# A change to a kernel

A Trainium2 kernel in raw Bass. Each change is traced through the code before it is run; then its result is given, and at the end why.

## The inputs

From the reference program:

~~~python
D_MODEL = 1024
BATCH = 1
SEQ = 256
DEPTH = 4
N_MIXERS = 3
N_A = (DEPTH + 2) // 3
N_B = (DEPTH + 1) // 3
N_C = DEPTH // 3
ATTN_GROUPS = ((128, 1), (512, 4), (2048, 16))
N_GROUPS = len(ATTN_GROUPS)
HEADS_PER_GROUP = 16
HEAD_DIM = 64
ROT_DIM = HEAD_DIM // 4
ROPE_THETA = 500000.0
QKV_WIDTH = 3 * N_GROUPS * HEADS_PER_GROUP * HEAD_DIM
ATTN_OUT_WIDTH = HEADS_PER_GROUP * HEAD_DIM
SC_WIDTH = 3
CONF_CONV_WIDTH = 31
FFN_DIM = 2816
FFN_CONV_WIDTH = 3
EPS_RMS = 1e-6
EPS_LN = 1e-5
NEG_INF = -1e30
DEPTH_2 = 1
N_META = 16
A_HEADS = 4
A_DK = 64
A_DV = 2 * A_DK
B_HEADS = 4
B_DQ = 128
B_DC = 256
B_DV = 128
IDX_HEADS = 8
IDX_DIM = 64
IDX_TOPK_MAX = 256
REL_BUCKETS = 32
REL_MAX_DIST = 128
N_BIAS_HEADS = A_HEADS + B_HEADS
D_FF = 2816
Q_BLOCK = 128
EPS = 1e-6
A_SCALE = A_DK ** -0.5
B_SCALE = B_DC ** -0.5
N_IN = sum(IN_SIZES)
IN_SPLITS = [int(v) for v in np.cumsum(IN_SIZES)[:-1]]
D_MIX = A_HEADS * A_DV + B_HEADS * B_DV
_drawn_inputs = setup_inputs
def setup_inputs(seed=0):
    out = dict(first_inputs(seed))
    for name, value in second_inputs(seed + 1).items():
        if name != "x":
            out[name + "_2"] = value
    return out
def setup_inputs(seed=0):
    import zlib
    import numpy as np
    out = dict(_drawn_inputs(seed))
    spreads = {}
    factors = {'cc_b_pw1': 7.819,
     'cc_b_dw': 3.794,
     'cc_ln_b': 7.971,
     'cc_b_pw2': 4.695,
     'rel_bias_2': 5.611,
     'ffn1_norm_2': 8.0,
     'mix_norm_2': 7.46,
     'a_q_norm_2': 8.0,
     'a_k_norm_2': 8.0,
     'a_lambda_q2_2': 26.448,
     'a_lambda_k2_2': 22.84,
     'a_subln_2': 200.0,
     'b_kv_norm_2': 8.0,
     'b_q_norm_2': 8.0,
     'ffn2_norm_2': 23.109,
     'a_lambda_q1_2': 8.0,
     'a_lambda_k1_2': 8.0}
    for name, (base, spread) in spreads.items():
        noise = np.random.default_rng([zlib.crc32(name.encode()), seed]).standard_normal(out[name].shape)
        drawn = base * np.exp(spread * noise) if base else spread * noise
        out[name] = __import__('jax').numpy.asarray(drawn.astype(out[name].dtype))
    for name, factor in factors.items():
        out[name] = (out[name] * factor).astype(out[name].dtype)
    return out
~~~

## The kernel

This version passes the check below. Parts that the changes do not touch are left out, as marked.

~~~python
import math
from contextlib import ExitStack
import numpy as np
import concourse.bass as bass
from concourse import mybir
F32 = mybir.dt.float32
F32R = mybir.dt.float32r
BF16 = mybir.dt.bfloat16
I32 = mybir.dt.int32
ALU = mybir.AluOpType
ACT = mybir.ActivationFunctionType
AX = mybir.AxisListType.X
P = 128
SEQ = 256
META = 16
TW = SEQ + META
D = 1024
KD = D // P
FF = 2816
KF = FF // P
# ... lines 21 to 28 left out
HEADS = 16
HD = 64
UNIT = SEQ + 2 * HD
N_BIAS = 8
BUCKETS = 32
SKEW = 400
# ... lines 35 to 45 left out
C_MASK = C_CAUSAL + TW
C_END = C_MASK + 1024
def constants():
# ... lines 49 to 69 left out
    for par in range(2):
        at = C_MASK + par * 512
# ... lines 72 to 85 left out
    def __init__(self, kind, n, kts, src, c0=META, w=SEQ, gain=0, bias=None, scale=1.0, layer=0, no=0):
        self.kind, self.n, self.kts, self.src = kind, n, kts, src
        self.spb = len(kts)
        self.c0, self.w = c0, w
        self.gain, self.bias, self.scale, self.layer, self.no = gain, bias, scale, layer, no
        self.s0, self.off, self.base, self.before, self.prev, self.nxt = 0, 0, {}, None, None, None
# ... lines 92 to 115 left out
def build(nc, A, out):
    col, at = {}, 0
# ... lines 118 to 124 left out
    phases = []
# ... lines 126 to 142 left out
        kind = l % 3
# ... lines 144 to 185 left out
    count = dict(t=0, da=2, db=2, mid=0, pre=0, post=0, tok=0, chn=0, hid=0, hh=0, fm=2, fs=2, tap=0, sc=0)
    previous = None
    streams = []
    for ph in phases:
        ph.s0 = s
        ph.off = int(ph.ko and previous is None and count["post"] > 0)
        ph.base = dict(count)
        ph.before = previous
# ... lines 194 to 208 left out
        ph.follows = None
        if ph.kind in ("add", "postnorm"):
# ... lines 211 to 215 left out
        if ph.kind in ("ffn_in", "swiglu"):
# ... lines 217 to 222 left out
        if ph.kind in ("attention", "sc_b", "cc_mid"):
            count["hid"] += KD
        if ph.kind in ("sc_b", "cc_mid"):
            count["hh"] += KD
        if ph.kind in ("ffn_in", "cc_in", "swiglu", "sc_b"):
            count["sc"] += 4 * ph.n
    norm = None
    for ph, after in zip(phases, phases[1:]):
        ph.follows, after.prior, ph.next = after.kind, ph, after
    for ph in phases:
        norm = ph if ph.kind == "prenorm" else norm
        ph.norm = norm
# ... lines 235 to 238 left out
    for prev, ph in zip(streams, streams[1:]):
        prev.nxt, ph.prev = ph, prev
    final = Phase("end", 0, [], None)
    final.base, final.before = count, previous
    n_par_loads = par_loads()
    with ExitStack() as ctx:
        def sb(name, shape, dt=F32):
            return ctx.enter_context(nc.sbuf_tensor(name, shape, dt))
        def sem(name):
            return ctx.enter_context(nc.semaphore(name))
# ... lines 249 to 251 left out
        rpre = sb("rpre", [P, TW])
# ... lines 253 to 255 left out
        base = nc.sbuf_base
        where = [base]
        def region(nbytes):
            at = where[0]
            where[0] += -(-nbytes // 32) * 32
            return at
        TILE = TW * 4
        R_A = region(2 * KD * TILE)
        R_M = region(2 * KD * TILE)
        R_H = region(2 * KF * TILE)
        R_Q = region(48 * SEQ * 4)
# ... lines 267 to 269 left out
        a_hi = put("a_hi", [P, KD, TW], R_A, F32R)
        a_lo = put("a_lo", [P, KD, TW], R_A + KD * TILE, F32R)
# ... lines 272 to 305 left out
        skew_stage = put("skew_stage", [N_BIAS, SKEW], R_Q + 14 * D + D // 2)
# ... lines 307 to 315 left out
        iw_row = put("iw_row", [P, SEQ], o2 + 8 * SEQ * 4 + 3072 + 6144 + 8192)
# ... lines 317 to 354 left out
        ps = ctx.enter_context(nc.psum_tensor("ps", [P, 8, 512], F32))
# ... lines 356 to 359 left out
        tile_done, drained_a, drained_b = sem("tile_done"), sem("drained_a"), sem("drained_b")
        x_landed, ident_landed, const_landed = sem("x_landed"), sem("ident_landed"), sem("const_landed")
        hot_landed = sem("hot_landed")
        h_first = sem("h_first")
        raw_first = sem("raw_first")
        par_landed, par_landed_pool = sem("par_landed"), sem("par_landed_pool")
        pos_landed, lam_landed, rel_landed = sem("pos_landed"), sem("lam_landed"), sem("rel_landed")
        consts_cast, par_turned, par_ready = sem("consts_cast"), sem("par_turned"), sem("par_ready")
        start_set, chain, lam_exp, cc_silu = sem("start_set"), sem("chain"), sem("lam_exp"), sem("cc_silu")
        rel_done, skew_ready, skew_stored, bias_landed = (
            sem("rel_done"), sem("skew_ready"), sem("skew_stored"), sem("bias_landed"))
        trig_ready, lprod_ready, lam_done = sem("trig_ready"), sem("lprod_ready"), sem("lam_done")
        arg_ready = sem("arg_ready")
        sq_ready, sum_done, std_ready, rpre_ready, ahi_ready, a_ready = (
            sem("sq_ready"), sem("sum_done"), sem("std_ready"), sem("rpre_ready"), sem("ahi_ready"), sem("a_ready"))
        h_ready, osq_ready, obias_ready, hT_ready = sem("h_ready"), sem("osq_ready"), sem("obias_ready"), sem("hT_ready")
        scaled, rcol_done, rcol_ready = sem("scaled"), sem("rcol_done"), sem("rcol_ready")
# ... lines 377 to 394 left out
        iw_ready, iw_turned, iw_copied = sem("iw_ready"), sem("iw_turned"), sem("iw_copied")
# ... lines 396 to 398 left out
        ik_landed, ik_cast, ik_lo, va_turned, va_copied = (
            sem("ik_landed"), sem("ik_cast"), sem("ik_lo"), sem("va_turned"), sem("va_copied"))
# ... lines 401 to 410 left out
        gn_sq, gn_sum, gn_std, gn_out = sem("gn_sq"), sem("gn_sum"), sem("gn_std"), sem("gn_out")
        ix_done, ix_relu, ix_used = sem("ix_done"), sem("ix_relu"), sem("ix_used")
# ... lines 413 to 419 stand in the diff
                body(0, False)
            if n > lo + 1:
                with eng.Fori(lo, n - 1) as i:
                    body(i, False)
            body(n - 1, True)
        def slot_free(eng, ph, i, j):
# ... lines 426 to 428 left out
            if ph.off and isinstance(i, int) and (i, j) in ((0, 1), (1, 0)):
                eng.wait_ge(tile_done, ph.base["t"] - 2 * j)
                return
            if ph.kind == "out" and j >= 2:
                eng.wait_ge(mid_used, ph.base["mid"] + j - 1)
# ... lines 434 to 440 stand in the diff
            elif j == 0 and ph.spb == 2:
                eng.wait_ge(tile_done, i * 4 + (ph.base["t"] - 2))
            elif j == 0:
                eng.wait_ge(mid_used, i * 4 + ph.base["mid"])
            elif j == 4:
                eng.wait_ge(tile_done, i * 4 + (ph.base["t"] + 2))
            else:
                eng.wait_ge(mid_used, i * 4 + (ph.base["mid"] + {2: 1, 3: 2, 5: 3}[j]))
        def slab_after_two(ph):
            return (ph, 1, 0) if ph.n > 1 else (ph.nxt, 0, 0)
        def first_column(ph, i):
            return META if ph.kind == "z" or ph.kind == "heads" and i % 2 == 0 else 0
        def first_slab_from(ph):
            return {"attention": 1, "cc_mid": 1, "sc_b": 3, "ffn_in": 6}[ph.prior.kind]
        def row_max(dve, no, n, x):
            u0, at = 2 * HEADS * no, 2 * (n % 3) + x
# ... lines 457 to 459 left out
            dve.tensor_tensor_reduce(prob[:, at, 0:UNIT], ps[:, 4 + 2 * (n % 2) + x, 0:UNIT],
                                     maskb[:, (n % 2) * 512:(n % 2) * 512 + UNIT], -1.0, 3.0e38, ALU.add, ALU.min,
                                     nmax[:, at:at + 1]).then_inc(max_ready, 1)
        def row_exp(act, no, n, x):
            at = 2 * (n % 3) + x
            act.wait_ge(max_ready, 2 * HEADS * no + 2 * n + x + 1)
            act.activation(prob[:, at, 0:UNIT], prob[:, at, 0:UNIT], ACT.Exp, scale=-1.0, bias=nmax[:, at:at + 1],
                           accum_out=rsum[:, at:at + 1]).then_inc(exp_ready, 1)
        def normalise(dve, no, n, x):
            at, u = 2 * (n % 3) + x, 2 * HEADS * no + 2 * n + x + 1
            dve.wait_ge(exp_ready, u)
            dve.reciprocal(rinv[:, at:at + 1], rsum[:, at:at + 1]).then_inc(rinv_ready, 1)
            dve.wait_ge(rinv_ready, u)
            dve.tensor_scalar(prob[:, at, 0:UNIT], prob[:, at, 0:UNIT], rinv[:, at:at + 1], None, ALU.mult
# ... lines 474 to 484 left out
        def h_wait(eng, ph, k):
            b = ph.before
            if k % 4 < 2:
                eng.wait_ge(drained_a, b.base["da"] + 2 * (k // 4) + k % 2 + 1)
            else:
                eng.wait_ge(drained_b, b.base["db"] + 2 * (k // 4) + k % 2 + 1)
# ... lines 491 to 515 left out
        ik_hi, ik_low = (put(f"ik_{part}", [P, KD, 72], R_H + (KF + KD + 9) * TILE + at * 2304, F32R)
# ... lines 517 to 545 left out
        def head_constants(dve, link):
# ... lines 547 to 549 left out
            dve.tensor_copy(spread8[:].rearrange("p t (m d) -> p (t m) d", m=2),
                            ident[0:8, 0:8].rearrange("p (n a) -> p n a", a=1).to_broadcast([8, 8, HD]))
# ... lines 552 to 556 left out
        def head_sums(pe, t):
            g, c = t // 4, head_from[t]
            pe.wait_ge(gn_sq, 3 + t)
            if t == 0:
                pe.wait_ge(drained_b, index_ready)
# ... lines 562 to 587 left out
            dve.wait_ge(head_spread, t + 1)
            dve.scalar_tensor_tensor(out=z[:, t, c:], in0=z[:, t, c:], scalar=head_gain[t], in1=ps[:, HEAD_BANK[t], 0:TW - c],
                                     op0=ALU.mult, op1=ALU.mult).then_inc(gn_out, 1)
        attn = [n for n, ph in enumerate(phases) if ph.kind == "attention"][0]
        rel_phase = phases[attn + 1]
        last_qk = [ph for ph in phases if ph.kind == "qk"][-1]
        rel_gap = [ph for ph in phases[attn:] if ph.kind == "postnorm"][0]
        def rel_sums(pe, ph):
            if ph is rel_gap:
                pe.wait_ge(rel_landed, 16)
                pe.wait_ge(hot_landed, 16)
                pe.matmul(ps[0:N_BIAS, 2, 0:SKEW - 1], relb, hot[:, 0:SKEW - 1], start=True, stop=True).then_inc(rel_done, 1)
        def rel_copies(act, ph):
            if ph is rel_gap:
# ... lines 602 to 610 stand in the diff
            act.activation(warm[:, loaded[0]:loaded[0] + 1], ident[:, 0:1], func)
        def unit(n):
            return (n % 8) // 4, n % 4
        SEL_STEPS = 2 + 2 * (TOPK // 8)
        SCORE_BANK = [4, 0, 2]
        B_heads = [ph for ph in phases if ph.kind == "heads"][0].base
        index_ready = B_heads["db"]
        def index_weights(pe):
            pe.wait_ge(iw_ready, 1)
            for q in range(2):
                mm = pe.transpose(ps[:, 7, 8 * q:8 * q + 8], iw_row[HD:HD + 8, q * P:(q + 1) * P], ident[HD:HD + 8, HD:HD + 8])
            mm.then_inc(iw_turned, 1)
        def index_scores(pe, n):
            q, head = n // 8, n % 8
            if n == 0:
                pe.wait_ge(drained_b, index_ready)
# ... lines 627 to 631 left out
            pe.matmul(ps[:, 6 + n % 2, 0:KEYS[q]], z[rows, 12 + head // 2, META + q * P:META + (q + 1) * P],
# ... lines 633 to 650 left out
        def select(dve, step):
            for q in range(2):
# ... lines 653 to 658 left out
                if step == 0:
                    dve.wait_ge(bias_landed, 32)
# ... lines 661 to 668 left out
        def latent_query(pe, n, B):
# ... lines 670 to 677 left out
            else:
                pe.wait_ge(drained_b, B["db"] + 4 + t - 2 + 1)
# ... lines 680 to 703 left out
        def turn_values(pe, head, B):
# ... lines 705 to 709 left out
            else:
                pe.wait_ge(drained_b, B["db"] + 7 + head - 2)
# ... lines 712 to 722 left out
        def mix_scores(pe, n):
            q, head = unit(n)
            w, bank = KEYS[q], SCORE_BANK[n % 3]
            if n == 0:
                pe.wait_ge(bias_landed, 32)
# ... lines 728 to 775 left out
        def turned_copy(eng, n):
            q, _ = unit(n)
            eng.wait_ge(t2_done, n + 1)
            if n >= 2:
                eng.wait_ge(o2_done, n - 1)
# ... lines 781 to 883 left out
        def mix2_tensor(pe, B):
# ... lines 885 to 919 left out
            pe.wait_ge(drained_b, B["db"])
# ... lines 921 to 933 left out
        def load_params(eng, share, landed):
            row, n = 0, 0
            for name, rows in param_rows():
# ... lines 937 to 951 left out
                for dst, piece in pieces:
                    if n % 2 == share:
                        eng.dma_start(dst, piece).then_inc(landed, 16)
# ... lines 955 to 957 left out
        def _(sp):
# ... lines 959 to 974 left out
            for ph in phases:
                if not ph.n:
                    continue
                if ph.kind == "ckv":
                    sp.wait_ge(tile_done, ph.prev.base["t"])
# ... lines 980 to 984 left out
                def load(i, j):
                    src = ph.src(i, j)
                    sp.wait_ge(lo_ready, i * ph.spb + (ph.slab(j) - 1))
# ... lines 988 to 994 left out
                if ph.kind == "out":
                    if ph.bias is not None:
                        sp.wait_ge(h_ready, 4 * ph.base["post"])
                        sp.dma_start(b_row[:], ph.bias.to_broadcast([P, D])).then_inc(bias_row_landed, 16)
                    for j in range(ph.spb):
                        load(0, j)
                        if j == first_slab_from(ph):
                            sp.wait_ge(tile_done, ph.base["t"])
# ... lines 1003 to 1006 left out
                    sp.dma_start(g_row[:], ph.gain.to_broadcast([P, D])).then_inc(gain_landed, 16)
# ... lines 1008 to 1027 left out
        def _(act):
            g0 = A["mix_norm_pre"].rearrange("a d -> (a d)").rearrange("(r p) -> r p", p=P)
            act.dma_start(gain0_stage[:], g0[0:KD, :]).then_inc(ident_landed, 16)
            act.dma_start(pos_i[:], A["positions"].to_broadcast([P, SEQ])).then_inc(pos_landed, 16)
# ... lines 1032 to 1050 left out
            def split_hi(ph, i, j):
                act.wait_ge(raw_landed[ph.slot(j)], (i * (ph.spb // 2) + (ph.slab(j) // 2 + 1)) * 16)
# ... lines 1053 to 1062 left out
            def split_ahead(ph, i, is_last):
                if not is_last:
                    split_hi(ph, i + 1, 0)
                elif ph.nxt is not None:
                    split_hi(ph.nxt, 0, ph.nxt.off)
# ... lines 1068 to 1077 left out
            for ph in phases:
                B = ph.base
                if ph.kind == "prenorm" and ph.before is None:
# ... lines 1081 to 1107 left out
                    if w == TW:
                        act.wait_ge(meta_landed, 16)
                        act.activation(square_out[0:META].rearrange("p a c -> p (a c)"), m_stage[:], ACT.Square, accum_out=hsum[0:META, 4:5]
                                       ).then_inc(hsq_ready, 1)
                        act.wait_ge(hsq_ready, 1)
                        act.activation(hstd[0:META, 2:3], hsum[0:META, 4:5], ACT.Sqrt, bias=eps_rms[0:META], scale=1.0 / D
# ... lines 1114 to 1120 left out
                    act.copy(rpre[:, 0:w], ps[:, 7, 0:w]).then_inc(row_ready, 1)
                    if not ph.dense.off:
                        first_casts()
                elif ph.kind == "prenorm":
                    n, c0, w = B["pre"], ph.c0, ph.w
                    for k in range(KD):
                        h_wait(act, ph, k)
                        g = par[:, ph.gain + k:ph.gain + k + 1]
                        act.activation(a_hi[:, k, 0:w], h[:, k, c0:c0 + w], ACT.Copy, scale=g).then_inc(ahi_ready, 1)
# ... lines 1130 to 1132 left out
                    act.wait_ge(sum_done, B["chn"] + 1)
                    act.activation(std[:, 0:w], ps[:, 7, 0:w], ACT.Sqrt, bias=eps_rms, scale=1.0 / D
                                   ).then_inc(std_ready, 1)
                    if ph.follows in TABLES:
                        load_table(act, TABLES[ph.follows])
                elif ph.kind == "z":
                    act.wait_ge(skew_stored, 16)
                    act.wait_ge(ik_landed, 16)
                    act.copy(ik_hi[:], raw_ik[:]).then_inc(ik_cast, 1)
                elif ph.kind == "qk":
                    def body(i, is_last):
                        split_second(ph, i)
                        ahead(ph, i, is_last)
                    bodies(act, ph.n, body, ko=True)
                elif ph.kind == "v":
# ... lines 1148 to 1151 left out
                    for i in range(ph.n):
# ... lines 1153 to 1158 left out
                        split_ahead(ph, i, i == ph.n - 1)
                        for t in range(2):
                            act.wait_ge(tile_done, i * 4 + (B["t"] + t + 3))
                            drained = (drained_a, drained_b)[t]
# ... lines 1163 to 1167 left out
                            for u in range(2):
                                rows = slice(u * HD, (u + 1) * HD)
                                to = rows if group == 1 else slice((1 - u) * HD, (2 - u) * HD)
                                at = i * 512 + (u + 1 - group) * D
                                mm = act.activation(v_tok[t][to, at:at + 512], ps[rows, bank, :], ACT.Copy,
# ... lines 1173 to 1191 left out
                elif ph.kind == "out":
                    q0 = 4 * B["post"]
                    def square(n):
                        act.wait_ge(tile_done, B["t"] + n + 1)
# ... lines 1196 to 1252 left out
                elif ph.kind in ("swiglu", "cc_in"):
                    w = ph.w
                    def body(i, is_last):
                        split_second(ph, i)
                        for j in range(2):
                            act.wait_ge(scaled, i * 4 + (B["sc"] + j + 1))
                            act.wait_ge(drained_b, i * 2 + (B["db"] + j - 1))
# ... lines 1260 to 1262 left out
                            else:
                                act.activation(sg[:, j, 0:w], src, ACT.Sigmoid,
                                               bias=par[:, bass.ds(i * 2 + (col["cc_b_pw1"] + KD + j), 1)]
# ... lines 1266 to 1273 left out
                elif ph.kind == "sc_b":
                    def body(i, is_last):
                        split_hi(ph, i, 1)
                        for j in range(4):
                            if j == 2:
                                split_ahead(ph, i, is_last)
                            sem_j = drained_a if j < 2 else drained_b
# ... lines 1281 to 1284 left out
                elif ph.kind == "cc_mid":
# ... lines 1286 to 1301 left out
                    for k in range(KD):
                        act.wait_ge(cc_back, k + 1)
                        act.activation(work[:, k, 0:SEQ], ps[:, (0, 2, 1, 3)[k % 4], 0:SEQ], ACT.Silu,
                                       scale=par[:, col["cc_ln_g"] + k:col["cc_ln_g"] + k + 1],
                                       bias=par[:, col["cc_ln_b"] + k:col["cc_ln_b"] + k + 1]).then_inc(cc_silu, 1)
# ... lines 1307 to 1313 stand in the diff
                    split_ahead(ph, 0, True)
                    for f in range(2):
                        act.wait_ge(drained_a, B["da"] + f + 1)
                        latent_squares(act, f)
                elif ph.kind == "heads":
                    for m in range(4 * ph.n):
                        if m % 4 == 0:
                            split_hi(ph, m // 4, 1)
                        elif m % 4 == 2 and m < 14:
                            split_ahead(ph, m // 4, False)
# ... lines 1324 to 1332 left out
                        if 2 <= m <= 9:
# ... lines 1334 to 1336 left out
                            else:
                                act.wait_ge(drained_b, B["db"] + 2 * (t // 4) + t % 2 + 1)
# ... lines 1339 to 1344 left out
                        if m == 14:
                            for k in range(3):
                                value_copy(act, k)
                            split_ahead(ph, m // 4, True)
# ... lines 1349 to 1358 left out
        def _(dve):
# ... lines 1360 to 1374 left out
            dve.memset(mark[:, 1:2], 0.0).then_inc(drained_b, 2)
# ... lines 1376 to 1417 left out
            def split_lo(ph, i, j):
# ... lines 1419 to 1424 left out
                dve.wait_ge(hi_ready, i * ph.spb + (ph.slab(j) + 1))
# ... lines 1426 to 1437 left out
            def split_ahead(ph, i, is_last):
                if not is_last:
                    split_lo(ph, i + 1, 0)
                elif ph.nxt is not None and ph.nxt.off:
                    split_low_half(ph.nxt, 0)
                elif ph.nxt is not None:
                    split_lo(ph.nxt, 0, 0)
# ... lines 1445 to 1461 left out
            def scale_in_place(ph, i, j, w):
                dve.wait_ge(tile_done, i * 4 + (ph.base["t"] + j + 1))
                tile = ps[:, j, 0:w]
                dve.tensor_tensor(tile, tile, rpre[:, 0:w], ALU.mult).then_inc(scaled, 1)
            def rope(ph, i, j, part):
                n = i * 4 + (4 * ph.n * ph.no + j + 1)
                dve.wait_ge(tile_done, i * 4 + (ph.base["t"] + j + 1))
                dve.wait_ge(rope_ready, n)
                dve.tensor_tensor(rope_sin[:, j, :], ps[:, j, 0:SEQ], rope_tab[:, 2 * part + 1, :], ALU.mult).then_inc(rope_in, 1)
                dve.tensor_tensor(rope_cos[:, j, :], ps[:, j, 0:SEQ], rope_tab[:, 2 * part, :], ALU.mult
                                  ).then_inc(drained_a if j < 2 else drained_b, 1)
# ... lines 1473 to 1486 left out
            def residual_first(post):
                dve.wait_ge(out_gained, 4 * post + 2)
                for at, end in ((0, P), (P, 512)):
                    op = dve.scalar_tensor_tensor(out=h_chunk(1)[:, at:end], in0=gained[1][:, at:end], scalar=orstd[:, 1:2],
                                                  in1=h_chunk(1)[:, at:end], op0=ALU.mult, op1=ALU.add)
                    op.then_inc(h_ready if at else h_first, 1)
            for ph in phases:
                B = ph.base
                if ph.kind == "prenorm":
                    n, w = B["pre"], ph.w
                    def moments(c):
                        at = 12 * (c % 2) + 6 * (c // 2)
                        dve.bn_stats(hstat[:, at:at + 6], h_chunk(c)).then_inc(hst_ready, 1)
# ... lines 1500 to 1558 left out
                    if ph.before is None:
                        if w == TW:
                            dve.wait_ge(hstd_ready, B["tok"] + 2)
                            link(dve.reciprocal(rtok[0:META, 2:3], hstd[0:META, 2:3]))
                            op = dve.tensor_scalar(spread[0:META, 2, 0:META], ident[0:META, 0:META], rtok[0:META, 2:3], None,
# ... lines 1564 to 1566 left out
                    else:
                        split_lo(*slab_after_two(ph.dense))
                        dve.wait_ge(std_ready, B["chn"] + 1)
                        dve.reciprocal(rpre[:, 0:w], std[:, 0:w]).then_inc(rpre_ready, 1)
                        dve.wait_ge(rpre_ready, B["chn"] + 1)
                elif ph.kind == "postnorm":
# ... lines 1573 to 1581 left out
                elif ph.kind == "v":
                    if not ph.no:
                        first_small()
                    with dve.Fori(0, ph.n - 1) as i:
                        split_lo(ph, i, 1)
                        split_ahead(ph, i, False)
# ... lines 1588 to 1590 left out
                            row_max(dve, ph.no, n, x)
                    for x in range(2):
                        normalise(dve, ph.no, 0, x)
# ... lines 1594 to 1608 stand in the diff
                        dve.wait_ge(tile_done, B["t"] + m + 1)
                        o = z[:, m, lo:TW] if m < 12 else work[:, m - 12, :]
                        dve.tensor_tensor(o, ps[:, m % 4, lo:TW], rpre[:, lo:TW], ALU.mult
                                          ).then_inc(drained_a if m % 4 < 2 else drained_b, 1)
                    for m in range(4 * ph.n):
# ... lines 1614 to 1623 left out
                        elif m % 4 == 2 and m < 14:
                            split_ahead(ph, m // 4, False)
# ... lines 1626 to 1637 left out
                        if m == 14:
                            split_ahead(ph, m // 4, True)
# ... lines 1640 to 1645 left out
                elif ph.kind == "qk":
                    dve.wait_ge(tables_ready, 1)
                    for part in range(2):
                        dve.tensor_tensor(rope_tab[:, 2 * part, :], trc[:, part, :], rpre[:, 0:SEQ], ALU.mult)
                        last = dve.tensor_tensor(rope_tab[:, 2 * part + 1, :], trs[:, part, :], rpre[:, 0:SEQ], ALU.mult)
                    link(last)
                    if ph is last_qk:
                        dve.wait_ge(skew_stored, 16)
                    def body(i, is_last, part):
                        split_second(ph, i)
                        for j in range(4):
                            if j == 2:
                                ahead(ph, i, is_last)
# ... lines 1659 to 1665 left out
                elif ph.kind == "z":
                    head_constants(dve, link)
                    dve.wait_ge(ik_cast, 1)
                    dve.tensor_tensor(ik_low[:], raw_ik[:], ik_hi[:].bitcast(F32), ALU.subtract).then_inc(ik_lo, 1)
                    for j in range(4):
                        dve.wait_ge(tile_done, B["t"] + j + 1)
                        dve.tensor_tensor(z[:, 12 + j, META:TW], ps[:, j, META:TW], rpre[:, META:TW], ALU.mult
                                          ).then_inc(drained_a if j < 2 else drained_b, 1)
                elif ph.kind == "out":
                    for j in range(1, ph.spb):
# ... lines 1676 to 1682 left out
                    split_ahead(ph, 0, True)
                elif ph.kind == "add":
# ... lines 1685 to 1687 left out
                    def add(i, j):
                        dve.wait_ge(tile_done, i * 4 + (B["t"] + j + 1))
                        o = h[:, bass.ds(i * 4 + j, 1), ph.c0:ph.c0 + w].rearrange("p a t -> p (a t)")
                        dve.scalar_tensor_tensor(out=o, in0=ps[:, 4 + j, 0:w], scalar=ph.scale, in1=o, op0=ALU.mult,
                                                 op1=ALU.add).then_inc(drained_a if j < 2 else drained_b, 1)
                    def body(i, is_last):
                        split_lo(ph, i, 1)
                        if ph.spb == 6:
# ... lines 1696 to 1699 left out
                        if ph.spb == 6:
# ... lines 1701 to 1725 left out
                elif ph.kind == "ffn_in":
                    taps = col["ffn_w_conv"] + ph.layer * 3 * 2 * KF
                    def tap(i, j, back):
                        g = par[:, bass.ds(i * 2 + (taps + (2 - back) * 2 * KF + (j % 2) + (j // 2) * KF), 1)]
                        return dve.scalar_tensor_tensor(out=cv[:, j, back:SEQ], in0=ps[:, j, 0:SEQ - back],
                                                        scalar=g, in1=cv[:, j, back:SEQ], op0=ALU.mult, op1=ALU.add)
                    def conv(i, js):
# ... lines 1733 to 1735 left out
                        for j in js:
                            dve.wait_ge(tap_mid, i * 4 + (B["tap"] + j + 1))
                            tap(i, j, 2).then_inc(drained_a if j < 2 else drained_b, 1)
# ... lines 1739 to 1746 left out
                        conv(i, (2, 3))
                    bodies(dve, ph.n, body, ko=True)
                elif ph.kind in ("swiglu", "cc_in"):
                    w = ph.w
                    if ph.kind == "cc_in":
                        dve.wait_ge(skew_stored, 16)
                        dve.memset(gpad[:, :, 0:PAD], 0.0).then_inc(pad_set, 1)
                        dve.wait_ge(pad_set, 1)
                    def body(i, is_last):
                        split_second(ph, i)
                        scale_in_place(ph, i, 0, w)
                        scale_in_place(ph, i, 1, w)
                        ahead(ph, i, is_last)
                        for j in range(2):
                            dve.wait_ge(drained_a, i * 2 + (B["da"] + j + 1))
                            if ph.kind == "swiglu":
                                dve.tensor_tensor(sg[:, j, 0:w], sg[:, j, 0:w], rpre[:, 0:w], ALU.mult).then_inc(scaled, 1)
                            else:
                                scale_in_place(ph, i, 2 + j, w)
                        for j in range(2):
                            dve.wait_ge(tile_done, i * 4 + (B["t"] + 3 + j))
                            dve.wait_ge(scaled, i * 4 + (B["sc"] + 3 + j))
                            if ph.kind == "swiglu":
                                dve.wait_ge(hid_ready, i * 2 + (B["hid"] + j - 1))
                                dve.tensor_tensor(hs[:, j, 0:w], ps[:, 2 + j, 0:w], sg[:, j, 0:w], ALU.mult
                                                  ).then_inc(drained_b, 1)
                            else:
                                o = gpad[:, bass.ds(i * 2 + j, 1), PAD:PAD + SEQ].rearrange("p a t -> p (a t)")
                                dve.scalar_tensor_tensor(
                                    out=o, in0=ps[:, 2 + j, 0:w],
                                    scalar=par[:, bass.ds(i * 2 + (col["cc_b_pw1"] + j), 1)],
                                    in1=sg[:, j, 0:w], op0=ALU.add, op1=ALU.mult).then_inc(drained_b, 1)
                    bodies(dve, ph.n, body, ko=True)
                elif ph.kind == "sc_ch":
                    dve.wait_ge(skew_stored, 16)
                    link(dve.tensor_tensor(rstd[:, 0:SEQ], rpre[:, 0:SEQ], rpre[:, 0:SEQ], ALU.mult))
                    def body(i, is_last):
                        split_second(ph, i)
                        for j in range(2):
                            dve.wait_ge(tile_done, i * 4 + (B["t"] + j + 1))
# ... lines 1787 to 1789 left out
                        for j in range(2):
                            dve.wait_ge(tile_done, i * 4 + (B["t"] + 3 + j))
                            dve.wait_ge(drained_a, i * 2 + (B["da"] + j + 1))
                            dve.tensor_tensor(ch[:, 2 + j, :], ps[:, 2 + j, 0:SEQ], ch[:, j, :], ALU.mult
                                              ).then_inc(drained_b, 1)
                        w0 = col["sc_w_conv"]
                        for back in range(3):
                            for j in range(2):
                                dve.wait_ge(drained_b, i * 2 + (B["db"] + j + 1))
                                g = par[:, bass.ds(i * 2 + (w0 + (2 - back) * KD + j), 1)]
                                o = y_sc[:, bass.ds(i * 2 + j, 1), back:SEQ].rearrange("p a t -> p (a t)")
# ... lines 1801 to 1809 left out
                elif ph.kind == "sc_b":
                    for i in range(ph.n):
                        split_lo(ph, i, 1)
                        for j in range(4):
                            if j == 2:
                                split_ahead(ph, i, i == ph.n - 1)
                            scale_in_place(ph, i, j, SEQ)
                            dve.wait_ge(scaled, i * 4 + (B["sc"] + j + 1))
                            dve.tensor_tensor(work[:, 4 * i + j, 0:SEQ], ps[:, j, 0:SEQ], y_sc[:, 4 * i + j, :], ALU.mult
                                              ).then_inc(drained_a if j < 2 else drained_b, 1)
                elif ph.kind == "cc_mid":
# ... lines 1821 to 1825 left out
                    with dve.Fori(0, TAPS - 1) as j:
                        for c, k in enumerate(CC_DVE):
                            dve.wait_ge(cc_tap, j * len(CC_DVE) + (c + 1))
                            dve.scalar_tensor_tensor(out=cacc[:, k, :], in0=gpad[:, k, bass.ds(j, SEQ)],
# ... lines 1830 to 1835 left out
                    def moments(t, half):
                        at = 16 + 12 * t + 6 * half
# ... lines 1838 to 1864 left out
        def _(pool):
            load_params(pool, 1, par_landed_pool)
            for ph in phases:
                B = ph.base
                if ph.kind in ("ffn_in", "swiglu"):
                    w = ph.w
                    def body(i, is_last):
                        for j in range(2):
                            if ph.kind == "ffn_in":
                                pool.wait_ge(silu_ready, i * 2 + (B["fs"] + j + 1))
                                pool.wait_ge(drained_b, i * 2 + (B["db"] + j + 1))
# ... lines 1876 to 1878 left out
                            else:
                                pool.wait_ge(drained_b, i * 2 + (B["db"] + j + 1))
# ... lines 1881 to 1886 left out
                elif ph.kind == "cc_in":
# ... lines 1888 to 1890 left out
                    pool.wait_ge(tile_done, B["t"])
# ... lines 1892 to 1922 left out
                elif ph.kind == "mix2":
                    pool.wait_ge(drained_a, B["da"])
                    pool.wait_ge(drained_b, B["db"])
                    pool.wait_ge(bias_landed, 32)
# ... lines 1927 to 1933 left out
        def _(pe):
# ... lines 1935 to 1953 left out
            def mm3(o, wh, wl, xh, xl, start, stop):
                pe.matmul(o, wh, xh, start=start, stop=False)
                pe.matmul(o, wh, xl, start=False, stop=False)
                return pe.matmul(o, wl, xh, start=False, stop=stop)
# ... lines 1958 to 1976 left out
            def bank_free(ph, i, j):
                if j < 2:
                    pe.wait_ge(drained_a, i * 2 + (ph.base["da"] + j - 1))
                else:
                    pe.wait_ge(drained_b, i * 2 + (ph.base["db"] + j - 3))
            def slab_split(ph, i, j):
                pe.wait_ge(lo_ready, i * ph.spb + (ph.slab(j) + 1))
            def tile(ph, i, j):
# ... lines 1985 to 1993 left out
                mm.then_inc(tile_done, 1)
# ... lines 1995 to 1998 left out
            for ph in phases:
# ... lines 2000 to 2002 left out
                elif ph.ko:
# ... lines 2004 to 2009 left out
                    def turn_tokens(k, t):
                        at = w - SEQ + t * P
# ... lines 2012 to 2027 left out
                    if tok:
# ... lines 2029 to 2047 left out
                        if n and pre.prior is rel_gap:
                            pe.wait_ge(skew_ready, 1)
# ... lines 2050 to 2062 left out
                    for k in range(KD):
# ... lines 2064 to 2071 left out
                        for j in range(2):
                            c = slice(j * P, (j + 1) * P)
                            mm = pe.matmul(ps[:, j, lo:w], wh[:, k, c], a_lo[:, k, lo:w], start=False, stop=(k == KD - 1))
                            if k == KD - 1:
                                mm.then_inc(tile_done, 1)
# ... lines 2077 to 2089 left out
                    def spread_row():
# ... lines 2091 to 2094 left out
                        for t in range(2):
                            at = w - SEQ + t * P
# ... lines 2097 to 2131 left out
                elif ph.kind == "v":
# ... lines 2133 to 2135 left out
                    for i in range(ph.n):
                        for j in range(2):
# ... lines 2138 to 2145 left out
                            for t in range(2):
                                if j == 0 and i == 0:
                                    pe.wait_ge(drained_a, B["da"])
                                elif j == 0 and i == 1:
                                    pe.wait_ge(drained_b, B["db"])
                                elif j == 0:
                                    pe.wait_ge((drained_a, drained_b)[t], i - 1 + B["da" if t == 0 else "db"])
# ... lines 2153 to 2156 left out
                                if j == 1:
                                    mm.then_inc(tile_done, 1)
                            if j == 0:
                                mm.then_inc(tile_done, 2)
                elif ph.kind == "sc_b":
                    with pe.Fori(0, ph.n) as i:
                        for j in range(4):
# ... lines 2164 to 2170 left out
                            mm.then_inc(tile_done, 1)
                elif ph.kind == "out":
                    kf = sum(ph.kts[0::2])
                    pe.wait_ge(row_ready, B["tok"])
                    for j in range(ph.spb):
# ... lines 2176 to 2181 left out
                        for t in range(2):
# ... lines 2183 to 2186 left out
                            for k in range(ph.kts[j]):
# ... lines 2188 to 2191 left out
                                mm = mm3(out_chunk(n), hid_hi[:, k0 + k, c], hid_lo[:, k0 + k, c], wh[:, k, :], wl[:, k, :],
# ... lines 2193 to 2196 left out
                            if j >= ph.spb - 2:
                                mm.then_inc(tile_done, 1)
                        if j < ph.spb - 2:
                            mm.then_inc(mid_used, 1)
                elif ph.kind == "add":
                    if ph.spb == 2:
                        pe.wait_ge(oa_lo, 5)
                    w = ph.w
                    kf = KD if ph.spb == 2 else KF
                    with pe.Fori(0, ph.n) as i:
                        for pair in range(2):
                            k0 = 0
                            for part in range(ph.spb // 2):
                                s = ph.spb // 2 * pair + part
                                slab_split(ph, i, s)
                                for t in range(2):
                                    j = 2 * pair + t
                                    if part == 0:
                                        bank_free(ph, i, j)
                                    c = slice(t * P, (t + 1) * P)
                                    for k in range(ph.kts[s]):
                                        if j == 0 and ph.spb == 6:
                                            pe.wait_ge(hid_ready, B["hid"] - kf + k0 + k + 1)
                                        if j == 0 and ph.spb == 2:
                                            pe.wait_ge(ob_lo if k >= 4 else oa_lo, k + 1 if k >= 4 else k + 5)
                                        mm = mm3(ps[:, 4 + j, 0:w], w_hi[ph.slot(s)][:, k, c], w_lo[ph.slot(s)][:, k, c],
                                                 hid_hi[:, k0 + k, 0:w], hid_lo[:, k0 + k, 0:w], k0 + k == 0,
                                                 k0 + k == kf - 1)
                                    if k0 + ph.kts[s] == kf:
                                        mm.then_inc(tile_done, 1)
                                if k0 + ph.kts[s] < kf:
# ... lines 2228 to 2240 stand in the diff
                            mm = mm3(ps[:, j, 0:TW], w_hi[ph.slot(j)][:, k, 0:P], w_lo[ph.slot(j)][:, k, 0:P],
                                     a_hi[:, k, :], a_lo[:, k, :], k == 0, k == KD - 1)
                        mm.then_inc(tile_done, 1 + j)
# ... lines 2244 to 2280 left out
                elif ph.kind == "attention":
# ... lines 2282 to 2320 left out
                    pe.wait_ge(drained_b, B["db"] - 1)
                    for n in range(HEADS):
# ... lines 2323 to 2328 left out
                        if n == 1:
                            pe.wait_ge(drained_a, B["da"])
                            pe.wait_ge(drained_b, B["db"])
# ... lines 2332 to 2336 left out
                elif ph.kind == "cc_mid":
                    for t, k in enumerate(CC_PE):
                        even = 4 + 2 * (t % 2)
                        pe.wait_ge(drained_b, ph.prior.base["db"] + k + 1)
# ... lines 2341 to 2353 left out
                    pe.wait_ge(drained_b, B["db"])
# ... lines 2355 to 2407 left out
~~~

## The check

Each version is built for the chip and then run in the instruction-level simulator with its race detector on. The run must end, and the outputs must be finite and agree with the reference within bounds. A version can fail by a data race, a semaphore race, a deadlock, NaN or inf, wrong values, a read of memory that it has not written, or a refusal by the build. The simulator fills memory that was never written with NaN and refuses most reads of bytes that still belong to an earlier tile.

## Change 1, to the kernel above

~~~diff
--- before.py
+++ after.py
@@ -413,7 +413,7 @@
         s2_done, s2_biased, s2_max, s2_exp, s2_prob = (
             sem("s2_done"), sem("s2_biased"), sem("s2_max"), sem("s2_exp"), sem("s2_prob"))
         t2_done, t2_copied, o2_done = sem("t2_done"), sem("t2_copied"), sem("o2_done")
-        scratch = nc.dram_tensor("skew_scratch", (P, N_BIAS, SKEW), F32, kind="Internal").ap()
+        scratch = nc.dram_tensor("skew_scratch", (N_BIAS, SKEW), F32, kind="Internal").ap()
         def bodies(eng, n, body, ko=False):
             lo = 1 if ko else 0
             if ko:
@@ -434,7 +434,9 @@
             elif j == 1:
                 eng.wait_ge(tile_done, i * 4 + ph.base["t"])
             elif j == 0 and first:
-                if ph.prev.spb == 2 or ph.prev.kind == "out":
+                if ph.prev.kind == "ckv":
+                    eng.wait_ge(tile_done, ph.base["t"] - 3)
+                elif ph.prev.spb == 2 or ph.prev.kind == "out":
                     eng.wait_ge(tile_done, ph.base["t"] - 2)
                 else:
                     eng.wait_ge(mid_used, ph.base["mid"])
@@ -602,9 +604,7 @@
                 act.wait_ge(rel_done, 1)
                 act.copy(skew_stage[:, 0:SKEW - 1], ps[0:N_BIAS, 2, 0:SKEW - 1]).then_inc(skew_ready, 1)
                 act.wait_ge(skew_ready, 1)
-                act.dma_start(scratch[:, :, 0:SKEW - 1].rearrange("p h i -> h p i"),
-                              skew_stage[:, 0:SKEW - 1].rearrange("h (a i) -> h a i", a=1).to_broadcast([N_BIAS, P, SKEW - 1])
-                              ).then_inc(skew_stored, 16)
+                act.dma_start(scratch[:, 0:SKEW - 1], skew_stage[:, 0:SKEW - 1]).then_inc(skew_stored, 16)
         loaded = [0]
         def load_table(act, func):
             loaded[0] += 1
@@ -1307,7 +1307,7 @@
                         act.wait_ge(cc_silu, k + 1)
                         act.copy(hid_hi[:, k, 0:SEQ], work[:, k, 0:SEQ]).then_inc(hid_hi_ready, 1)
                 elif ph.kind == "ckv":
-                    skew = bass.AP(scratch.tensor, P - 1, [[N_BIAS * SKEW - 1, P], [SKEW, N_BIAS], [1, TW]])
+                    skew = bass.AP(scratch.tensor, P - 1, [[-1, P], [SKEW, N_BIAS], [1, TW]])
                     split_hi(ph, 0, 1)
                     act.dma_start(rel2, skew).then_inc(bias_landed, 16)
                     act.dma_start(tmp2[:, 0, :], A["const"][:, C_CAUSAL:C_CAUSAL + TW]).then_inc(bias_landed, 16)
@@ -1594,15 +1594,16 @@
                     split_ahead(ph, ph.n - 1, True)
                 elif ph.kind == "ckv":
                     split_lo(ph, 0, 1)
-                    dve.wait_ge(tile_done, B["t"] + 1)
-                    dve.tensor_tensor(z[0:HD, 18, :], ps[0:HD, 2, 0:TW], rpre[0:HD], ALU.mult)
-                    dve.tensor_tensor(iw_row[HD:HD + 8, :], ps[HD:HD + 8, 2, META:TW], rpre[HD:HD + 8, META:TW], ALU.mult
-                                      ).then_inc(iw_ready, 1)
-                    dve.tensor_tensor(z[HD:P, 18, :], ps[0:HD, 2, 0:TW], rpre[0:HD], ALU.mult).then_inc(drained_b, 2)
-                    split_ahead(ph, 0, True)
                     for j in range(2):
-                        dve.wait_ge(tile_done, B["t"] + 2 + 2 * j)
+                        dve.wait_ge(tile_done, B["t"] + (1, 4)[j])
                         dve.tensor_tensor(z[:, 16 + j, :], ps[:, j, 0:TW], rpre[:], ALU.mult).then_inc(drained_a, 1)
+                        if j == 0:
+                            split_ahead(ph, 0, True)
+                            dve.wait_ge(tile_done, B["t"] + 2)
+                            dve.tensor_tensor(z[0:HD, 18, :], ps[0:HD, 2, 0:TW], rpre[0:HD], ALU.mult)
+                            dve.tensor_tensor(iw_row[HD:HD + 8, :], ps[HD:HD + 8, 2, META:TW], rpre[HD:HD + 8, META:TW],
+                                              ALU.mult).then_inc(iw_ready, 1)
+                            dve.tensor_tensor(z[HD:P, 18, :], ps[0:HD, 2, 0:TW], rpre[0:HD], ALU.mult).then_inc(drained_b, 2)
                 elif ph.kind == "heads":
                     def drain(m):
                         lo = first_column(ph, m // 4)
@@ -2228,13 +2229,14 @@
                                     mm.then_inc(mid_used, 1)
                                 k0 += ph.kts[s]
                 elif ph.kind == "ckv":
-                    pe.wait_ge(ik_lo, 1)
-                    bank_free(ph, 0, 2)
-                    for k in range(KD):
-                        mm = mm3(ps[0:72, 2, 0:TW], ik_hi[:, k, :], ik_low[:, k, :], a_hi[:, k, :], a_lo[:, k, :], k == 0,
-                                 k == KD - 1)
-                    mm.then_inc(tile_done, 1)
                     for j in range(2):
+                        if j == 1:
+                            pe.wait_ge(ik_lo, 1)
+                            bank_free(ph, 0, 2)
+                            for k in range(KD):
+                                mm = mm3(ps[0:72, 2, 0:TW], ik_hi[:, k, :], ik_low[:, k, :], a_hi[:, k, :], a_lo[:, k, :],
+                                         k == 0, k == KD - 1)
+                            mm.then_inc(tile_done, 1)
                         slab_split(ph, 0, j)
                         bank_free(ph, 0, j)
                         for k in range(KD):
~~~

### Trace

1. The hunks, in order.
 - `scratch` goes from `(P, N_BIAS, SKEW)` to `(N_BIAS, SKEW)`, in DRAM.
 - `slot_free`, case `j == 0 and first`: a new branch for `ph.prev.kind == "ckv"` waits `tile_done >= base["t"] - 3`.
 - `rel_copies`: the store of `skew_stage` loses its 128-fold broadcast; `skew_stored` still gets 16.
 - ACT in `ckv`: the partition step of `skew` changes from `N_BIAS * SKEW - 1` to `-1`.
 - DVE in `ckv`: the drain of bank 0 into `z[:, 16]` and `split_ahead` now precede the drain of bank 2 (`z` 18, `iw_row`, `iw_ready`, `drained_b`). The waits become t+1, t+2, t+4.
 - PE in `ckv`: the 72-row index product into bank 2 moves from before tile j=0 to between j=0 and j=1.

2. Scratch extents. There are 8·400 = 3200 elements. The store `scratch[:, 0:SKEW - 1]` from `skew_stage[:, 0:SKEW - 1]` writes indices 0..398 of each of 8 rows; both sides are [8, 399]. The source is written by `act.copy(skew_stage[:, 0:SKEW - 1], ...)`, and `act.wait_ge(skew_ready, 1)` precedes the DMA. The bytes exist before they are read.

3. Does the skewed load read something unwritten? Its element is 127 − p + 400h + c.
 - p=0: head 0 reads 127..398.
 - p=64: head 0 reads 63..334.
 - p=127: head 0 reads 0..271.
 - Head 7 reads 2800..3198 overall.

 The index inside a row never exceeds 398, so column 399, which is never written, is never read. The lowest address is 0 and the highest 3198, below 3200. The old form was 127 + 3199p + 400h + c, that is 3200p + (127 − p) + 400h + c: row copy p at index 127 − p + c. The values are identical.

4. Is a step of −1 legal on the DRAM side? The destination `rel2` still steps partitions in its own dim 0; the −1 lies on DRAM, where each run of 272 fp32 is contiguous. Source rows overlap, and the Trainium skill's DMA page allows a source to repeat, forbidding repetition only in a destination. Its rule on partition steps concerns SBUF operands. On a negative DRAM step the Trainium skill does not say. The slowest dims are 128 for the load and 8 for the store, so k may be 8 for the store; a completion of 16 still means that all landed. Descriptors number about 1024 runs over 16 engines, far below 65,535. The arithmetic is sound; acceptance by the builder is a residual risk.

5. Is the load ordered after the store? Both are ACT DMAs, and queue order does not order a DMA's read after an earlier DMA's write, so a wait is needed. In phase `z`, ACT runs `act.wait_ge(skew_stored, 16)`, before its `ckv` block issues `act.dma_start(rel2, skew)`. Full count 16 means that the store landed, so the order closes. `rel2` and `tmp2` each add 16 to `bias_landed`; consumers wait for 32, so all of both must land.

6. `tile_done` counts, with t = B["t"] of `ckv`. On PE: j=0 ends with `mm.then_inc(tile_done, 1 + j)`, +1, giving t+1. The index product adds 1, giving t+2. Then j=1 adds 2, giving t+4. The inner loop rebinds `mm` before each increment, so each lands on the right last product. DVE waits `B["t"] + (1, 4)[j]`: t+1 before bank 0 and t+4 before bank 1; `B["t"] + 2` comes before bank 2. MATMULs complete in program order per the Trainium skill, so t+2 can be met only by the index product. The total stays 4, so later bases hold.

7. Is the weight slot of slab 0 released too early? The next stream's base is t+4. The new branch waits t+4−3 = t+1, which is exactly j=0, the only reader of slab 0. The old general branch, t+4−2 = t+2, would now wait for the index product too. The index product reads `ik_hi` and `ik_low`, not `w_hi` or `w_lo`. Slab 1 goes through `elif j == 1: eng.wait_ge(tile_done, i * 4 + ph.base["t"])`, t+4, which covers j=1. No reader is overtaken.

8. Can the moved `split_ahead` on DVE deadlock? Sequence on DVE: `split_lo(ph, 0, 1)`, wait t+1, drain bank 0, `split_ahead`, wait t+2, drain bank 2, wait t+4.
 - `split_ahead` waits `hi_ready` for the next phase's slab 0. ACT produces it after `split_hi(ph, 0, 1)`, and its slot condition is t+1, already met.
 - ACT's wait on `drained_a` comes after its `split_ahead`, so it does not block that production.
 - PE's index product needs `ik_lo`, raised by DVE in phase `z`, and `bank_free(ph, 0, 2)`: db−1, from phase `z`.
 - PE's j=1 needs `lo_ready` of slab 1, from the first DVE call, and `drained_a >= da`.

 No wait points back; the chain ends.

9. PSUM collisions. While DVE reads bank 0, PE writes bank 2 and then bank 1. While DVE reads bank 2, PE writes bank 1. The banks differ. PE's first writes wait `drained_a >= da-1` for bank 0, `drained_b >= db-1` for bank 2 and `drained_a >= da` for bank 1, all of which phase `z` meets with its two increments each. The next phase's bank 0 by the same formula waits for the old da+1, which is `z[:, 16]`'s drain; bank 1 waits da+2. `drained_b` rises by 2 in one increment after the third bank-2 read, so banks 2 and 3 cannot reopen early.

10. `drained_b` is attached only to the write of `z[HD:P, 18, :]`; does it still cover `z[0:HD, 18, :]` and `iw_row`? The three instructions keep their old mutual order, and `iw_ready` still sits on the `iw_row` write itself. The Trainium skill warns that the drain does not protect a same-engine read-after-write; none of the three reads another's output, nor `z[:, 16]`. Their inputs are PSUM and `rpre`, as before. The step adds no new reader.

11. One order did disappear: formerly `z[:, 16]` and `drained_a` da+1 came after the index product, so ACT's `latent_squares(act, 0)` did too. Now both can run while PE still reads `ik_hi` and `ik_low`. Would either write those bytes? `ik_hi` begins at `R_H + (KF + KD + 9) * TILE`, tile 39 of that region. The placements of `z` and of the squares' output are in parts left out, so an alias cannot be settled. `z[:, 12..15]` is already written in phase `z` after `ik_lo`, while the ik pieces are live for PE, so those tiles cannot overlap them; nothing printed shows tile 16 doing so.

12. `index_weights` needs `iw_ready`, raised before `drained_b` and before the wait for t+4, with no DVE wait between that needs PE's later work. Its PE call sites are left out. Reference counts such as `index_ready = B_heads["db"]` stay valid because the sum is unchanged.

13. Weighing: all counts, slots, banks and values agree. The riskiest new access is the `skew` load with step −1; its range 0..3198 lies inside what `act.dma_start(scratch[:, 0:SKEW - 1], ...)` writes, and `act.wait_ge(skew_stored, 16)` orders it. What remains is the builder's view of a negative DRAM step and the unseen alias of step 11. The forecast is a pass.

Verdict before the run: it passes the check (chance of passing: 73 in 100).

### Result

The version was refused by the build.

~~~text
ValueError: I-2813: neuron-cc cannot compile the DMA traced at kernel.py:1312. Its source access pattern on skew_scratch is [[-1, 128], [400, 8], [1, 272]] ([step, count] in elements, after Bass reshaped it to match the other side), starting at element 127. Dim 0 has a step of -1, and only a later dim may step backwards through DRAM. Issue one DMA for each step of dim 0, or copy in forward order and reorder afterwards (a matmul with a flipped identity reverses the partitions of finite values).
  line 2408, in kernel: r = _run(nc, [arrays], core_ids=[0])
~~~

## Trying a fix

The build refuses the load into `rel2` traced at kernel.py:1312. Its source on skew_scratch is `[[-1, 128], [400, 8], [1, 272]]` from element 127, and dim 0 may not step backwards through DRAM. Step 4 saw acceptance only as a residual risk. The change shrank `scratch` to one copy, so the old positive step 8·400 − 1 = 3199 became −1 in the `skew` line. Partition p needs elements 127 − p + 400h + c, so with one copy the start must fall as p rises. A repair must supply those starts without a stepping dim 0: one DMA per partition. Restoring 128 copies would undo the change. `bias_landed` must still total 32 for its printed waits, so 127 rows are counted on `skew_stored` and awaited before the last row is issued.

~~~diff
--- before.py
+++ after.py
@@ -1308,7 +1308,12 @@
                         act.copy(hid_hi[:, k, 0:SEQ], work[:, k, 0:SEQ]).then_inc(hid_hi_ready, 1)
                 elif ph.kind == "ckv":
-                    skew = bass.AP(scratch.tensor, P - 1, [[-1, P], [SKEW, N_BIAS], [1, TW]])
+                    def skew_row(p):
+                        row = bass.AP(scratch.tensor, P - 1 - p, [[N_BIAS * SKEW, 1], [SKEW, N_BIAS], [1, TW]])
+                        return act.dma_start(rel2[p:p + 1, :, :], row)
                     split_hi(ph, 0, 1)
-                    act.dma_start(rel2, skew).then_inc(bias_landed, 16)
+                    for p in range(P - 1):
+                        skew_row(p).then_inc(skew_stored, 16)
+                    act.wait_ge(skew_stored, 16 * P)
+                    skew_row(P - 1).then_inc(bias_landed, 16)
                     act.dma_start(tmp2[:, 0, :], A["const"][:, C_CAUSAL:C_CAUSAL + TW]).then_inc(bias_landed, 16)
                     split_ahead(ph, 0, True)
~~~

Each source is now a single row block with steps 400 and 1, starting at 127 down to 0. `skew_stored` reaches 16 + 127·16 = 2048 before the last row adds to `bias_landed`, which still ends at 32. Waits for 16 stay safe, because ACT passed that count before the new increments. Risks are the slicing of `rel2`, whose definition is left out, the larger count, and the alias left open in step 11. A pass is likelier than not. Chance of passing: 75 in 100.

The patched version passed the check.

The run confirms that the build takes the 128 single-partition loads and that the outputs agree; the patched version was not run on a chip. The patch cures the fault for the check and keeps the single copy in `scratch`. It gives up the one-DMA load, and ACT now waits for 127 rows before `split_ahead(ph, 0, True)`. That `rel2` could be sliced was a guess at a left-out line; the build bears it out. The alias of step 11 drew no complaint. One DMA per partition is not the only repair, although the text before the run says that a repair must supply the starts that way: the build's message also names a copy in forward order with the partitions reordered afterwards.

## Why change 1 failed

The rule that decides the case comes from the build's message: neuron-cc takes no DRAM pattern whose dim 0 steps backwards; only a later dim may. Before the change, the replicated `scratch` protected this load: each partition read its own copy, so stepping one copy forward outweighed stepping one element back, and dim 0 stayed positive.

On a chip. The build refuses this version, so no program exists and nothing reaches a chip.

The trace in hindsight. Step 4 went wrong. It saw the negative step, then called the arithmetic sound and left acceptance by the builder as "a residual risk". Contiguous runs and addresses in range do not make a legal source. Step 3 had the contrary sign in hand: the old form reads the same values with a forward step, at the price of a 128-fold store. That replication has no other printed purpose, so it hinted that dim 0 had to step forwards. Step 13 named this very load the riskiest access, argued for it by range and by `act.wait_ge(skew_stored, 16)`, neither of which bears on whether the pattern is allowed, and forecast a pass with the builder's view still open.

The range 0 to 3198 and the `tile_done` counts of step 6 recount correctly. The patched version keeps the reordered `ckv` code of DVE and PE and passes, so in the check that order brought no second fault. The placements that step 11 lacked are still not printed.

To carry over. When a change alters the access pattern with which a DMA reads DRAM, as by replacing replicated copies with one, check the sign of dim 0: neuron-cc refuses a backward step there even when every address is in range.
